# A change to a kernel

A Trainium2 kernel in raw Bass. Each change is traced through the code before it is run; then its result is given, and at the end why.

## The inputs

From the reference program:

~~~python
D_MODEL = 1024
BATCH = 1
SEQ = 512
DEPTH = 1
CHUNK = 64
EPS = 1e-6
N_BRANCH = 2
CONV_DIM = D_MODEL
CONV_WIDTH = 3
SSM_EXPAND = 2
D_SSM = SSM_EXPAND * D_MODEL
SSM_HEAD_DIM = 64
SSM_HEADS = D_SSM // SSM_HEAD_DIM
SSM_GROUPS = 8
SSM_STATE = 128
SSM_CONV_WIDTH = 4
SSM_CONV_DIM = D_SSM + 2 * SSM_GROUPS * SSM_STATE
DT_MIN = 1e-3
DT_MAX = 1e-1
D_FF = 4 * D_MODEL
N_MOD = 6
GRID_W = 64
CTX_LEN = 256
N_MIXERS = 3
D_FF_2 = 4 * D_MODEL
N_DIRS = 2
GLA_HEADS = 4
GLA_DK = D_MODEL // 2
GLA_DV = D_MODEL
GLA_HK = GLA_DK // GLA_HEADS
GLA_HV = GLA_DV // GLA_HEADS
GLA_IN = 2 * GLA_DK + 2 * GLA_DV
GLA_GATE_RANK = 16
GLA_TAU = 16.0
GLA_CHUNK = 64
MLSTM_HEADS = 4
MLSTM_INNER = 2 * D_MODEL
MLSTM_HD = MLSTM_INNER // MLSTM_HEADS
MLSTM_QKV_BLOCK = 4
MLSTM_N_BLOCKS = MLSTM_INNER // MLSTM_QKV_BLOCK
MLSTM_CONV = 4
MLSTM_CHUNK = 64
POOL_WINDOWS = (2, 4, 8, 16)
POOL_GROUP = D_MODEL // len(POOL_WINDOWS)
_drawn_inputs = setup_inputs
def setup_inputs(seed=0):
    out = dict(first_inputs(seed))
    for name, value in second_inputs(seed + 1).items():
        if name != "x":
            out[name + "_2"] = value
    return out
def setup_inputs(seed=0):
    import zlib
    import numpy as np
    out = dict(_drawn_inputs(seed))
    spreads = {}
    factors = {'ssm_conv_b': 8.0,
     'd_skip': 6.867,
     'ssm_norm_w': 3.193,
     'c_ctx_2': 3.812,
     'ada_b_2': 3.274,
     'norm1_g_2': 6.783,
     'norm2_g_2': 19.283,
     'gla_b_a_2': 5.661,
     'gla_g_head_2': 8.0,
     'final_g_2': 7.805}
    for name, (base, spread) in spreads.items():
        noise = np.random.default_rng([zlib.crc32(name.encode()), seed]).standard_normal(out[name].shape)
        drawn = base * np.exp(spread * noise) if base else spread * noise
        out[name] = jnp.asarray(drawn.astype(out[name].dtype))
    for name, factor in factors.items():
        out[name] = (out[name] * factor).astype(out[name].dtype)
    return out
~~~

## The kernel

This version passes the check below. Parts that the changes do not touch are left out, as marked.

~~~python
import concourse.bass as bass
from concourse import mybir
from contextlib import ExitStack
P = 128
D = 1024
T = 512
TC = 256
TA = T + TC
KT = D // P
SSM_GROUPS = 8
HEADS = 32
CH = 128
NCH = T // CH
# ... lines 14 to 87 left out
CCOL, _at = {}, 0
for _n, _w in CONSTS:
    CCOL[_n] = _at
    _at += _w
NCON = _at
# ... lines 93 to 98 left out
def build(nc, xT, ctxT, units, w_dt, w_a1, w_a2, ada1, ada2, params, consts, gconsts, outT):
    f32, f32r, i32 = mybir.dt.float32, mybir.dt.float32r, mybir.dt.int32
    ALU, ACT = mybir.AluOpType, mybir.ActivationFunctionType
    scratch = nc.dram_tensor("decay_rows", (2, HEADS, T), f32, kind="Internal").ap()
    ctx = ExitStack()
    with ctx:
# ... lines 105 to 109 left out
            def take(self, name, shape, dt=f32):
                n = 4
                for s in shape[1:]:
                    n *= s
                t = nc.alloc_sbuf_tensor_at(name, shape, dt, offset=self.at)
                self.at += (n + 31) // 32 * 32
                assert self.at <= self.end, (name, self.at, self.end)
                return t
        def sem(name):
            return ctx.enter_context(nc.semaphore(name))
        keep = Region(base, 7648)
        par = keep.take("par", [P, NPAR])
        con = keep.take("con", [P, NCON])
# ... lines 123 to 137 left out
        RV = ureg.end
# ... lines 139 to 144 left out
        RT = mreg.end
        WORK = end - RT
# ... lines 147 to 157 left out
        sr = Region(RT, WORK)
        pads = sr.take("pads", [P, 2, T + 3])
        bc = sr.take("bc", [P, 2, 2, T])
        xs = sr.take("xs", [P, 2, T])
        YS, ES = sr.at, sr.at + 8192 + 4096
        ys = sr.take("ys", [P, 2, 2, T])
        zs = sr.take("zs", [P, 2, T])
        es = sr.take("es", [P, NCH, 4, CH])
        eac = sr.take("eac", [P, 2, T])
# ... lines 167 to 173 stand in the diff
        slabs = [nc.alloc_sbuf_tensor_at(f"slab{i}", [P, 2 * D], f32, offset=at) for i, at in
                 enumerate([RU + 8192 * i for i in range(4)] + [RV + 40960 + 8192 * i for i in range(3)] + [YS])]
        macc = nc.alloc_sbuf_tensor_at("macc", [P, 2 * D], f32, offset=ES)
        xdt = v14.take("xdt", [P, 2, 256])
        xend = v14.take("xend", [P, 2, 256])
        v14l = Region(RV + 32768 + 14 * 2048, 4096)
# ... lines 180 to 185 stand in the diff
        aring = cr.take("aring", [P, ARING, 512])
        CT = cr.at
        ccx = cr.take("ccx", [P, T + 2])
        ccs = cr.take("ccs", [P, T])
        ct = cr.take("ct", [P, T])
        cy = cr.take("cy", [P, T])
# ... lines 192 to 229 left out
        wa1 = early.take("wa1", [P, KT * P])
        csq = early.take("csq", [P, 2, TC])
        cacc = early.take("cacc", [P, TC])
        crs = early.take("crs", [P, TC])
        psum = [ctx.enter_context(nc.psum_tensor(f"bank{i}", [P, T], f32)) for i in range(8)]
# ... lines 235 to 241 stand in the diff
        epsilons = con[:, CCOL["epsilons"]:CCOL["epsilons"] + 128]
        def pc(name, j=0):
            return par[:, PCOL[name] + j:PCOL[name] + j + 1]
        def pcd(name, j):
            return par[:, bass.ds(PCOL[name] + j, 1)]
        sgs = Region(RV + 8 * 2048, 16384).take("sgs", [P, KT, T])
        w_loaded = [sem(f"w_loaded{i}") for i in range(RAW)]
        w_hi = sem("w_hi")
        w_split = sem("w_split")
        unit_done = sem("unit_done")
        bank_free = [sem(f"bank_free{i}") for i in range(4)]
        in_ld = sem("in_ld"); slab_ld = [sem(f"slab_ld{i}") for i in range(8)]
        x_ld = sem("x_ld")
# ... lines 255 to 275 left out
        def hi_part(act, at, quads):
            act.wait_ge(w_loaded[at % RAW], (quads * 2 + at // RAW + 1) * 16)
            wait(act, unit_done, quads * 4 + at - AHEAD)
            act.activation(whi[:, at % SLOTS, :], wraw[:, at % RAW, :], ACT.Copy).then_inc(w_hi, 1)
# ... lines 280 to 285 left out
        def lo_part(dve, at, quads):
            dve.wait_ge(w_hi, quads * 4 + at + 1)
            dve.tensor_tensor(wlo[:, at % SLOTS, :], wraw[:, at % RAW, :],
                              whi[:, at % SLOTS, :].bitcast(f32), ALU.subtract).then_inc(w_split, 1)
# ... lines 290 to 292 left out
        def split_products(pe, out, hi, lo, rhs_hi, rhs_lo, first, last, tiles_ready=None):
            for k in range(KT):
# ... lines 295 to 299 left out
                mm = pe.matmul(out, wl, rhs_hi(k), start=False, stop=last and k == KT - 1)
            return mm
        def pe_unit(pe, ph, it, k, rhs_hi, rhs_lo, out_i=None, first=True, last=True, tiles_ready=None):
# ... lines 303 to 333 left out
        norm_sem = {s: sem(f"norm_{s}") for s in ("sq", "added", "summed", "rs", "t", "hi", "u")}
        class Norm:
# ... lines 336 to 354 left out
            def root(self, act, mean):
# ... lines 356 to 358 left out
                act.activation(self.rs[:, :n], self.rs[:, :n], ACT.Exp, scale=-0.5).then_inc(norm_sem["rs"], 1)
            def modulate(self, act):
                for j in range(KT if self.hi is not None else 0):
# ... lines 362 to 364 left out
                    for dst in (self.hi(j), nsq[:, j % 2, :self.n]):
                        last = act.activation(dst, nt[:, j % 2, :self.n], ACT.Identity, scale=self.gain(j),
                                              bias=self.shift(j))
                    last.then_inc(norm_sem["hi"], 1)
# ... lines 369 to 384 left out
            def dve(self, dve, rs_ready=None, gain=None):
# ... lines 386 to 401 left out
                for j in range(KT):
                    dve.wait_ge(norm_sem["hi"], self.mods + j + 1)
                    dve.tensor_tensor(self.lo(j), nsq[:, j % 2, :n], self.hi(j).bitcast(f32),
                                      ALU.subtract).then_inc(norm_sem["u"], 1)
# ... lines 406 to 408 left out
        def double_square(act, f, j):
            act.wait_ge(norm_sem["added"], f.adds + j * 2)
            act.activation(nsq[:, 0, :], f.x(j), ACT.Square).then_inc(norm_sem["sq"], 1)
            act.activation(nsq[:, 1, :], f.x(j), ACT.Square, scale=f.gain(j)).then_inc(norm_sem["sq"], 1)
        def double_act(act, f, g):
            act.wait_ge(norm_sem["summed"], f.one + 2)
            act.activation(g.rs[:], g.bank[:], ACT.Ln, scale=1.0 / D, bias=eps_squared)
            act.drain()
            act.activation(g.rs[:], g.rs[:], ACT.Exp, scale=-0.5).then_inc(norm_sem["rs"], 1)
            g.modulate(act)
            act.activation(f.rs[:], f.bank[:], ACT.Ln, scale=1.0 / D, bias=eps)
            act.drain()
            act.activation(f.rs[:], f.rs[:], ACT.Exp, scale=-0.5).then_inc(norm_sem["rs"], 1)
        def double_pool(pool, f, j):
            for i in range(2):
# ... lines 424 to 426 left out
                else:
                    pool.tensor_tensor(nt[:, i, :], nt[:, i, :], nsq[:, i, :], ALU.add).then_inc(norm_sem["added"], 1)
# ... lines 429 to 436 left out
            pe.wait_ge(norm_sem["sq"], f.all + 2 * KT)
            sums(1, lambda i: nsq[:, i, :], False).then_inc(norm_sem["summed"], 2)
        def u_h(k):
            return uhi[:, k, :]
        def u_l(k):
# ... lines 442 to 448 stand in the diff
                wait(pe, S["b_dve"], 4 * g)
            b = psum[4 + c % 2]
            wait(pe, S["m_rdy"], 4 * g + c - 1)
            s = slice(c * CH, (c + 1) * CH)
            pe.matmul(b[:, 384:512], bc[:, par_, 0, s], bc[:, par_, 1, s], start=True, stop=True)
            for q in range(2):
                pe.transpose(b[:, q * 128:(q + 1) * 128], xs[:, q, s], ident)
            pe.transpose(b[:, 256:384], bc[:, par_, 0, s], ident).then_inc(S["pe_a"], 1)
        def pe_b(pe, g, par_, c):
            pe.wait_ge(S["m_rdy"], 4 * g + c + 1)
            wait(pe, S["b_dve"], 4 * g + c)
            if c == 0:
                wait(pe, S["f_ln"], g)
            s = slice(c * CH, (c + 1) * CH)
            for h in range(4):
                mm = pe.matmul(psum[6][(h % 2) * 64:(h % 2) * 64 + 64, (h // 2) * CH:(h // 2 + 1) * CH],
                               xdt[:, c % 2, h * 64:(h + 1) * 64], es[:, c, h, :], start=True, stop=True)
            if c > 0:
                for q in range(2):
                    mm = pe.matmul(psum[6][:, 256 + q * CH:256 + (q + 1) * CH], st[:, q * 128:(q + 1) * 128],
                                   bc[:, par_, 1, s], start=True, stop=True)
            if c < NCH - 1:
                mm = pe.matmul(psum[7][:, 0:256], bT[:, c % 2, :], xend[:, c % 2, :], start=True, stop=True)
            mm.then_inc(S["pe_b"], 1)
        def pe_n(pe, g):
            pe.wait_ge(S["f_add"], g + 1)
            pe.wait_ge(S["b_dve"], 4 * g + 4)
            pe.matmul(psum[6][:], ones, sqs[:, 0, :], start=True, stop=True).then_inc(S["f_pe"], 1)
        def pe_slot(pe, k, g, par_, prev):
            q = 1 - par_
            if prev and k == 0:
                pe_b(pe, g - 1, q, 0)
                pe_a(pe, g - 1, q, 2)
            if prev and k == 1:
                pe_b(pe, g - 1, q, 1)
                pe_a(pe, g - 1, q, 3)
            if prev and k in (2, 3):
                pe_b(pe, g - 1, q, k)
            if prev and k == 5:
                pe_n(pe, g - 1)
            if k in (4, 5) and not tail(g):
                pe_a(pe, g, par_, k - 4)
        def tail(g):
            return isinstance(g, int) and g == SSM_GROUPS
        def act_conv(act, g, par_, k, it, ph, ku):
            wait_unit(act, ph, it, ku)
            dst = conv_dst(par_, k)
            if k >= 2:
                wait(act, S["pe_a"], 4 * g)
                wait(act, S["y_skip"], g)
            wait(act, S["cv_d"], 4 * g + k - 1)
            ps = bank(ph, ku)
            act.activation(dst, ps[:], ACT.Identity, scale=pcd("ssm_w", 96 + 4 * g + k),
                           bias=pcd("ssm_b", 4 * g + k))
            act.activation(pads[:, k % 2, 3:], ps[:], ACT.Copy).then_inc(S["cv_a"], 1)
            act.drain().then_inc(freed(ph, ku), 1)
        def conv_dst(par_, k):
            return bc[:, par_, k, :] if k < 2 else xs[:, k - 2, :]
# ... lines 507 to 519 stand in the diff
                wait_unit(act, ph, it, ku)
                wait(act, S["f_y"], g)
                act.activation(zs[:, k - 4, :], bank(ph, ku)[:], ACT.Silu).then_inc(S["z_s"], 1)
                act.drain().then_inc(freed(ph, ku), 1)
# ... lines 524 to 537 stand in the diff
            dve.wait_ge(S["cv_a"], 4 * g + k + 1)
            dst = conv_dst(par_, k)
            for tap in range(3):
                last = dve.scalar_tensor_tensor(dst, pads[:, k % 2, tap:tap + T], pcd("ssm_w", 32 * tap + 4 * g + k),
                                                dst, ALU.mult, ALU.add)
                if tap < 2:
                    dve.drain()
            last.then_inc(S["cv_d"], 1)
        def per_head(t, c, g):
            return t[:, c, bass.ds(4 * g, 4)].unsqueeze(2).to_broadcast([P, 4, 64])
        def dve_a(dve, g, c):
            dve.wait_ge(S["pe_a"], 4 * g + c + 1)
            wait(dve, S["pe_b"], 4 * g + c - 1)
            b = psum[4 + c % 2]
            x4 = b[:, 0:256].rearrange("p (h f) -> p h f", h=4)
            dve.tensor_tensor(xdt[:, c % 2, :].rearrange("p (h f) -> p h f", h=4), x4, per_head(dtT, c, g), ALU.mult)
            if c < NCH - 1:
# ... lines 555 to 563 stand in the diff
            s = slice(c * CH, (c + 1) * CH)
            y = ys[:, par_, :, s]
            if c > 0:
                dve.wait_ge(S["eac_ld"], 64 * g + 64)
                dve.tensor_tensor(ty[:], psum[6][:, 256:512].rearrange("p (q t) -> p q t", q=2), eac[:, :, s], ALU.mult)
                dve.drain()
                dve.tensor_tensor(y, y, ty[:], ALU.add)
                dve.drain()
            dve.tensor_tensor(y, y, psum[6][:, 0:256].rearrange("p (q t) -> p q t", q=2), ALU.add)
            if c == 0:
                dve.tensor_copy(st[:], psum[7][:, 0:256])
            elif c < NCH - 1:
                s4 = st[:].rearrange("p (h f) -> p h f", h=4)
                dve.tensor_tensor(s4, s4, per_head(decT, c, g), ALU.mult)
                dve.drain()
                dve.tensor_tensor(st[:], st[:], psum[7][:, 0:256], ALU.add)
            dve.drain().then_inc(S["b_dve"], 1)
        def dve_slot(dve, k, g, par_, prev, here):
            if prev:
                q = 1 - par_
# ... lines 584 to 590 left out
                if k == 4:
                    dve_b(dve, g - 1, q, 3)
                    dve.wait_ge(S["z_s"], 2 * g)
                    dve.tensor_tensor(ys[:, q, :, :], ys[:, q, :, :], zs[:], ALU.mult).then_inc(S["f_y"], 1)
            if here and k < 4:
                dve_taps(dve, g, par_, k)
            if k == 5:
                if here:
                    dve.wait_ge(S["cv_s"], 4 * g + 4)
                    for q in range(2):
                        last = dve.tensor_scalar(ys[:, par_, q, :], xs[:, q, :], pcd("d_skip", 2 * g + q), None, ALU.mult)
                    last.then_inc(S["y_skip"], 1)
                    dve.drain()
                    dve_a(dve, g, 0)
                if prev:
                    q_ = 1 - par_
                    dve.wait_ge(S["f_rs"], g)
# ... lines 608 to 610 left out
                    dve.drain().then_inc(S["f_n"], 1)
                if prev:
                    at = bass.ds(2 * g - 2, 2)
                    dve.wait_ge(S["f_hi"], g)
                    dve.tensor_tensor(vlo[:, at, :], ys[:, q_, :, :], vhi[:, at, :].bitcast(f32),
                                      ALU.subtract).then_inc(S["f_fin"], 1)
                    dve.drain()
        def pool_squares(pool, g):
            pool.wait_ge(S["f_sq"], g)
            pool.tensor_tensor(sqs[:, 0, :], sqs[:, 0, :], sqs[:, 1, :], ALU.add).then_inc(S["f_add"], 1)
        def pool_group(pool, g):
            def load(c):
                wait(pool, S["pe_b"], 4 * g - 4 + c + 1)
# ... lines 624 to 645 stand in the diff
                    pool.dma_start(eac[64 * hh:64 * hh + 64, q, :],
                                   scratch[1, bass.ds(4 * g + 2 * q + hh, 1), :].rearrange("a t -> (a t)").partition_broadcast(64)
                                   ).then_inc(S["eac_ld"], 16)
            if not (isinstance(g, int) and g == 0):
                pool_squares(pool, g)
        def x_tile(j):
            return xr[:, bass.ds(j, 1), :].rearrange("p a t -> p (a t)")
# ... lines 653 to 655 left out
        N2 = {n: sem(n) for n in ("x2_ld", "cc_a", "cc_x", "cc_y", "cc_h", "cc_l", "cg_a", "co_d", "mh", "ml", "wo_d", "ada_ld0", "ada_ld1", "ada_ld2", "ada_ld3", "ada_used", "ada_read", "ada_mod", "r_h", "r_l", "dn_d", "out_st")}
# ... lines 657 to 661 left out
        G = {n: sem(n) for n in ("xc_ld", "gcon_ld", "c_sq", "c_add", "c_sum", "c_rs", "c_u", "uc_h", "uc_l",
# ... lines 663 to 673 left out
        def ada_load(pool, laps, src, col0, ks, steps):
            def step(it):
                for n, k in enumerate(ks):
                    wait(pool, N2["ada_used"], it * len(ks) + (laps - 1) * ARING + n + 1)
                    pool.dma_start(aring[:, n % ARING, :], src[k * P:(k + 1) * P, bass.ds(it * 512 + col0, 512)]
                                   ).then_inc(N2[f"ada_ld{n % ARING}"], 16)
            run(pool, steps, step, peel_first=laps == 0)
        def ada_piece(dve, laps, it, ks, n, accs):
            k, per = ks[n], len(ks) // ARING
            dve.wait_ge(N2[f"ada_ld{n % ARING}"], it * (16 * per) + (laps + n // ARING + 1) * 16)
            for ccol, acc0 in accs:
                acc = aacc[:, bass.ds(it * 512 + acc0, 512)]
                w, c = aring[:, n % ARING, :], c_act[:, ccol + k:ccol + k + 1]
                if k == 0:
                    last = dve.tensor_scalar(acc, w, c, None, ALU.mult)
                else:
                    last = dve.scalar_tensor_tensor(acc, w, c, acc, ALU.mult, ALU.add)
            last.then_inc(N2["ada_used"], 1)
# ... lines 692 to 698 left out
        def ada_dve(dve, n, parts):
            dve.wait_ge(N2["ada_read"], n)
            for dst, src, count, bias in parts:
                dve.tensor_tensor(mod[:, dst:dst + count], psum[7][:, 256 + src:256 + src + count],
                                  par[:, bias:bias + count], ALU.add)
# ... lines 704 to 717 left out
        def mlp_up_dve(dve, ph, done, beside=lambda it, k: None):
            def step(it):
                for k in range(4):
# ... lines 721 to 723 left out
                    dve.tensor_tensor(vlo[:, at, :].rearrange("p a t -> p (a t)"), hq[:, k % 2, :],
                                      vhi[:, at, :].rearrange("p a t -> p (a t)").bitcast(f32),
                                      ALU.subtract).then_inc(N2["r_l"], 1)
# ... lines 727 to 758 left out
        def out_hi(act, ph, square, before=lambda: None):
# ... lines 760 to 845 left out
        def values_act(act, h, pair):
# ... lines 847 to 851 left out
            act.activation(vt[:, h % 2, 2 * pair:2 * pair + 2, :], gla_bank(use)[:].rearrange("p (i v) -> p i v", i=2),
                           ACT.Copy).then_inc(G["v_a"], 1)
# ... lines 854 to 860 left out
        def keys_ctx_act(act, h):
            act.wait_ge(unit_done, GLA0 + k_at(h) + 1)
            act.activation(kf[:, :TC], gla_bank(k_use(h) + 1)[:, :TC], ACT.Copy).then_inc(G["k_a"], 1)
            act.drain().then_inc(gla_freed(k_use(h) + 1), 1)
        def queries_act(act, h):
            act.wait_ge(unit_done, GLA0 + q_at(h) + 1)
            wait(act, G["zl"], 2 * h)
            act.activation(qf[:], gla_bank(q_use(h))[:], ACT.Copy, scale=float(P) ** -0.5).then_inc(G["q_a"], 1)
# ... lines 869 to 883 left out
        def gate_act(act, h, d):
            bias = pc("b_a", h + 4 * d)
# ... lines 886 to 894 left out
            act.activation(ez[d][:], ez[d][:], ACT.Ln, bias=1.0).then_inc(G["za"], 1)
# ... lines 896 to 912 left out
        def decay_act(act, h, d):
            act.wait_ge(G["zb"], 2 * h + d + 1)
            act.activation(gld[:, h % 2, d, :], glb[:, d, :], ACT.Exp, scale=1.0 / TAU)
            act.activation(ez[d][:], ez[d][:], ACT.Exp, scale=-1.0 / TAU).then_inc(G["ex"], 1)
            act.activation(ki[h % 2][:, d, :], zz[d][:, TC:], ACT.Exp, scale=-1.0 / TAU)
            act.activation(qd[h % 2][:, d, :], zz[d][:, TC:], ACT.Exp, scale=1.0 / TAU).then_inc(G["exq"], 1)
# ... lines 919 to 968 left out
        def att_dve(dve, h, p):
# ... lines 970 to 980 left out
            dve.tensor_tensor(atts[:, p, :], am[:, 0, :], am[:, 1, :], ALU.add).then_inc(G["att_d"], 1)
# ... lines 982 to 1016 left out
        def states_dve(dve, h, i):
            dve.wait_ge(G["st_p"], 6 * h + i + 1)
            for d in range(2):
# ... lines 1020 to 1023 left out
                else:
                    dve.scalar_tensor_tensor(gst[:, d, :], gst[:, d, :], gld[:, h % 2, d, 12 + r:13 + r], new,
                                             ALU.mult, ALU.add).then_inc(G["st_d"], 1)
# ... lines 1027 to 1038 left out
        def out_root_act(act, h):
# ... lines 1040 to 1043 left out
            act.activation(ors[:], ors[:], ACT.Exp, scale=-0.5).then_inc(G["o_rs"], 1)
# ... lines 1045 to 1055 left out
        def out_hi_act(act, h):
            act.wait_ge(G["r_m"], 2 * h + 2)
            dst = ohl[h][0][:] if h < 3 else uhi[:, 0:2, :]
            act.activation(dst, og[h % 3][:], ACT.Copy).then_inc(G["o_hi"], 1)
# ... lines 1060 to 1077 left out
        def down1b_act(act, square):
            for u in range(16):
# ... lines 1080 to 1089 left out
                if u == 11:
                    act.wait_ge(G["wa1_ld"], 16)
                    act.activation(wa1h[:], wa1[:], ACT.Copy).then_inc(G["wa1_h"], 1)
                if u == 14:
# ... lines 1094 to 1097 left out
                    act.activation(crs[:], crs[:], ACT.Exp, scale=-0.5).then_inc(G["c_rs"], 1)
            for j in (6, 7):
                square(j, 0)
        def down1b_dve(dve, b2):
            for u in range(16):
# ... lines 1103 to 1111 left out
                if u == 12:
                    dve.wait_ge(G["wa1_h"], 1)
                    dve.tensor_tensor(wa1l[:], wa1[:], wa1h[:].bitcast(f32), ALU.subtract).then_inc(G["wa1_l"], 1)
# ... lines 1115 to 1223 left out
        def gla_start_act(act):
            act.wait_ge(G["c_u"], KT)
            act.activation(uch[:], xc[:], ACT.Copy).then_inc(G["uc_h"], 1)
# ... lines 1227 to 1300 left out
        def gla_start_dve(dve):
            lo_part(dve, GLA0 + 3, 0)
            dve.wait_ge(G["uc_h"], 1)
            dve.tensor_tensor(ucl[:], xc[:], uch[:].bitcast(f32), ALU.subtract).then_inc(G["uc_l"], 1)
# ... lines 1305 to 1382 left out
        def _(sp):
            sp.dma_start(par[:], params).then_inc(in_ld, 16)
            sp.dma_start(con[:], consts).then_inc(in_ld, 16)
# ... lines 1386 to 1390 left out
            sp.dma_start(dw[:], w_dt).then_inc(S["dw_ld"], 16)
# ... lines 1392 to 1410 left out
        def _(pool):
            pool.memset(pads[:, :, 0:3], 0.0).then_inc(S["pad0"], 1)
            norm_a.pool(pool)
            pool.wait_ge(S["scr_st"], 32)
            pool.wait_ge(S["dt_done"], 1)
# ... lines 1416 to 1419 left out
            pool.wait_ge(S["f_fin"], SSM_GROUPS)
# ... lines 1421 to 1433 left out
            def gates(h):
                wait(pool, G["z_d"], h * 2)
                for d in range(2):
                    pool.dma_start(wa2c[32 * d:32 * d + 16, :], w_a2[d, :, bass.ds(h * P, P)]).then_inc(G["wa2_ld"], 16)
            gates(0)
            def context_sum(j):
# ... lines 1440 to 1442 left out
                else:
                    pool.tensor_tensor(cacc[:], cacc[:], csq[:, j % 2, :], ALU.add).then_inc(G["c_add"], 1)
# ... lines 1445 to 1460 left out
        def _(act):
            act.wait_ge(in_ld, 32)
            act.activation(c_act[:], par[:, PCOL["c"]:PCOL["c"] + 24], ACT.Silu).then_inc(S["cact"], 1)
            def before_modulation():
                act.wait_ge(S["dw_ld"], 16)
                act.activation(dwh[:], dw[:], ACT.Copy).then_inc(S["dw_hi"], 1)
                act.activation(nega[:], pc("a_log"), ACT.Exp).then_inc(S["dt_nega"], 1)
# ... lines 1468 to 1472 left out
            act.wait_ge(S["dt_ps"], 1)
            act.activation(dx[:], psum[4][:], ACT.Identity, bias=pc("dt_bias"))
# ... lines 1475 to 1477 left out
            act.activation(de[:], de[:], ACT.Exp, scale=-1.0).then_inc(S["dt_e"], 1)
            act.wait_ge(S["dt_w"], 1)
            act.activation(dl[:], dd[:], ACT.Ln).then_inc(S["dt_ln"], 1)
            act.wait_ge(S["dt_ac"], 1)
            act.dma_start(scratch[0], dac[0:HEADS, :]).then_inc(S["scr_st"], 16)
            act.activation(dea[:], dac[:], ACT.Exp).then_inc(S["dt_ea"], 1)
            act.wait_ge(S["dt_ea"], 1)
            act.dma_start(scratch[1], dea[0:HEADS, :]).then_inc(S["scr_st"], 16)
# ... lines 1486 to 1498 stand in the diff
                for k in range(6):
                    split_hi(act, ph, it, k0 + k)
                    act_slot(act, k, g, par_, prev, it, ph, k0 + k, True)
            def ssm2(it):
                ssm(it, "ssm", 0, it * 2 + 1, 1, True)
# ... lines 1504 to 1514 left out
            act.wait_ge(S["f_fin"], SSM_GROUPS)
            act.dma_start(xr[:], xT.rearrange("(k p) t -> p k t", p=P)).then_inc(N2["x2_ld"], 16)
            only_hi(act, "ssm_out")
            def conv(it):
                for k in range(4):
                    split_hi(act, "conv", it, k)
                    wait_unit(act, "conv", it, k)
                    if k == 0:
                        wait(act, N2["cc_x"], it)
                        act.activation(ccs[:], bank("conv", 0)[:], ACT.Copy).then_inc(N2["cc_a"], 1)
                        act.drain().then_inc(freed("conv", 0), 1)
                    if k == 3:
                        at = bass.ds(it, 1)
# ... lines 1528 to 1530 left out
                        act.activation(vhi[:, at, :].rearrange("p a t -> p (a t)"), cy[:], ACT.Copy).then_inc(N2["cc_h"], 1)
# ... lines 1532 to 1535 left out
            def conv_out(it):
                for k in range(4):
                    split_hi(act, "conv_out", it, k)
                    act.wait_ge(N2["co_d"], it * 4 + k + 1)
                    act.activation(uhi[:, bass.ds(it * 4 + k, 1), :], mg[:, bass.ds(it * 4 + k, 1), :],
                                   ACT.Copy).then_inc(N2["mh"], 1)
# ... lines 1542 to 1557 left out
            norm_m.act(act, first=KT)
            mlp_up_act(act, "up2a", 32)
            only_hi(act, "down2a")
            mlp_up_act(act, "up2b", 48)
            out_hi(act, "down2b", ready_square(norm_f2, N2["dn_d"], 8))
            norm_f2.act(act, first=KT)
# ... lines 1564 to 1569 stand in the diff
                if k == 0:
                    dve.tensor_scalar(macc[:], slabs[k][:], c_act[:, k:k + 1], None, ALU.mult)
                else:
                    last = dve.scalar_tensor_tensor(macc[:], slabs[k][:], c_act[:, k:k + 1], macc[:], ALU.mult, ALU.add)
                if k < KT - 1:
                    dve.drain()
            last.then_inc(S["mod_acc"], 1)
            dve.wait_ge(S["dw_hi"], 1)
            dve.tensor_tensor(dwl[:], dw[:], dwh[:].bitcast(f32), ALU.subtract).then_inc(S["dw_lo"], 1)
            dve.wait_ge(S["mod_ps"], 1)
            dve.tensor_tensor(mod[:, 0:16], psum[7][:, 256:272], par[:, PCOL["b_ada"]:PCOL["b_ada"] + 16], ALU.add)
            dve.drain()
            dve.scalar_tensor_tensor(g1s[:, 0:8], mod[:, 8:16], 1.0, par[:, PCOL["ln1"]:PCOL["ln1"] + 8],
                                     ALU.add, ALU.mult)
# ... lines 1584 to 1588 left out
            dve.wait_ge(S["dt_e"], 1)
            dve.tensor_scalar(dd[:], de[:], 1.0, None, ALU.add).then_inc(S["dt_w"], 1)
            dve.drain()
            dve.reciprocal(dr[:], dd[:])
            dve.tensor_scalar(dac[:], dd[:], -1.0, None, ALU.add)
            dve.drain()
            dve.tensor_tensor(de[:], de[:], dac[:], ALU.subtract)
            dve.drain()
            dve.tensor_tensor(de[:], de[:], dr[:], ALU.mult)
            dve.wait_ge(S["dt_ln"], 1)
            dve.drain()
            dve.tensor_tensor(de[:], de[:], dl[:], ALU.add)
            dve.drain()
            dve.scalar_tensor_tensor(dd[:], dx[:], 0.0, de[:], ALU.max, ALU.add)
            dve.wait_ge(S["dt_nega"], 1)
            dve.drain()
            dve.tensor_scalar(dr[:], dd[:], nega[:], -1.0, ALU.mult, ALU.mult)
# ... lines 1606 to 1612 stand in the diff
            dve.drain()
            dve.wait_ge(S["pad0"], 1)
            def ssm(it, ph, k0, g, par_, prev):
                for k in range(6):
                    split_lo(dve, ph, it, k0 + k)
                    dve_slot(dve, k, g, par_, prev, True)
# ... lines 1619 to 1630 left out
            def ssm_out(it):
                for k in range(4):
                    split_lo(dve, "ssm_out", it, k)
                    if k % 2:
                        m = mg[:, bass.ds(it * 2 + k // 2, 1), :].rearrange("p a t -> p (a t)")
# ... lines 1636 to 1640 left out
            def conv(it):
                for k in range(4):
# ... lines 1643 to 1645 left out
                    if k == 1:
# ... lines 1647 to 1652 left out
                        for tap in range(2):
                            dve.scalar_tensor_tensor(ct[:], ccx[:, tap:tap + T], pcd("conv_w", it + 8 * tap), ct[:],
                                                     ALU.mult, ALU.add)
# ... lines 1656 to 1661 left out
                    if k == 3:
                        at = bass.ds(it, 1)
                        dve.wait_ge(N2["cc_h"], it + 1)
                        dve.tensor_tensor(vlo[:, at, :].rearrange("p a t -> p (a t)"), cy[:],
                                          vhi[:, at, :].rearrange("p a t -> p (a t)").bitcast(f32),
                                          ALU.subtract).then_inc(N2["cc_l"], 1)
# ... lines 1668 to 1672 left out
            def conv_out(it):
                for k in range(4):
                    at = bass.ds(it * 4 + k, 1)
# ... lines 1676 to 1680 left out
                    dve.tensor_tensor(m, m, ct[:], ALU.add).then_inc(N2["co_d"], 1)
                    dve.drain()
                    dve.wait_ge(N2["mh"], it * 4 + k + 1)
                    dve.tensor_tensor(ulo[:, at, :].rearrange("p a t -> p (a t)"), m,
                                      uhi[:, at, :].rearrange("p a t -> p (a t)").bitcast(f32),
                                      ALU.subtract).then_inc(N2["ml"], 1)
# ... lines 1687 to 1690 left out
            dve.scalar_tensor_tensor(g1s[:, 8:16], mod[:, 32:40], 1.0, par[:, PCOL["ln2"]:PCOL["ln2"] + 8],
                                     ALU.add, ALU.mult)
            dve.wait_ge(N2["x2_ld"], 16)
            dve.drain()
            def w_o(it):
                for k in range(4):
                    at = bass.ds(it * 4 + k, 1)
# ... lines 1698 to 1700 left out
                    dve.scalar_tensor_tensor(x, bank("w_o", k)[:], mod[:, bass.ds(it * 4 + 16 + k, 1)], x,
                                             ALU.mult, ALU.add).then_inc(N2["wo_d"], 1)
# ... lines 1703 to 1720 left out
            def gla_o(it):
                for k in range(4):
                    x = xr[:, bass.ds(it * 4 + k, 1), :].rearrange("p a t -> p (a t)")
                    split_lo(dve, "gla_o", it, k)
                    wait_unit(dve, "gla_o", it, k)
                    dve.scalar_tensor_tensor(x, bank("gla_o", k)[:], mod[:, bass.ds(it * 4 + 64 + k, 1)], x,
                                             ALU.mult, ALU.add).then_inc(G["go_d"], 1)
# ... lines 1728 to 1736 left out
        def _(pe):
            pe.wait_ge(in_ld, 32)
            norm_a.pe(pe)
            pe.wait_ge(S["mod_acc"], 1)
            for j in range(16):
                mm = pe.matmul(psum[7][:, 256 + j:257 + j], macc[:, j * P:(j + 1) * P], ones[:, 0:1], start=True, stop=True)
            mm.then_inc(S["mod_ps"], 1)
            pe.wait_ge(S["dw_lo"], 1)
            pe_first_units(pe, "ssm0", norm_a.ready, 1, (psum[4], dwh, dwl, S["dt_ps"]))
            def ssm(it, ph, k0, g, par_, prev):
                for k in range(6):
                    if prev or k > 0:
                        pe_unit(pe, ph, it, k0 + k, u_h, u_l)
                    if not prev and k == 1:
                        pe.wait_ge(S["dt_ac"], 1)
                        for a, src in ((0, dd), (1, dac)):
                            for c in range(NCH):
                                mm = pe.transpose(psum[5][:, a * 128 + c * 32:a * 128 + c * 32 + 32],
                                                  src[0:HEADS, c * CH:(c + 1) * CH], ident[0:HEADS, 0:HEADS])
# ... lines 1756 to 1762 stand in the diff
                    pe_slot(pe, k, g, par_, prev)
            def ssm2(it):
                ssm(it, "ssm", 0, it * 2 + 1, 1, True)
                ssm(it, "ssm", 6, it * 2 + 2, 0, True)
            ssm(0, "ssm0", 0, 0, 0, False)
# ... lines 1768 to 1773 left out
            pe.wait_ge(S["f_fin"], SSM_GROUPS)
            def ssm_out(it):
                for k in range(4):
                    half = k % 2
                    pe_unit(pe, "ssm_out", it, k, lambda t: v_h(t + 8 * half), lambda t: v_l(t + 8 * half),
                            out_i=k // 2, first=half == 0, last=half == 1)
# ... lines 1780 to 1838 left out
def packed_params(i):
# ... lines 1840 to 1844 left out
    bias = np.asarray(i["ssm_conv_b"][0])
# ... lines 1846 to 1862 left out
def constants():
# ... lines 1864 to 1866 left out
    last = np.zeros((P, P), f)
    last[P - 1] = 1.0
    con = [np.eye(P, dtype=f), np.ones((P, P), f), last, np.where(t >= s, 0.0, -1e30).astype(f),
# ... lines 1870 to 1875 left out
    return np.concatenate(con, axis=1), np.concatenate(gcon, axis=1)
def kernel(**inputs):
# ... lines 1878 to 1886 left out
    con, gcon = constants()
# ... lines 1888 to 1907 left out
~~~

## The check

Each version is built for the chip and then run in the instruction-level simulator with its race detector on. The run must end, and the outputs must be finite and agree with the reference within bounds. A version can fail by a data race, a semaphore race, a deadlock, NaN or inf, wrong values, a read of memory that it has not written, or a refusal by the build. The simulator fills memory that was never written with NaN and refuses most reads of bytes that still belong to an earlier tile.

## Change 1, to the kernel above

~~~diff
--- before.py
+++ after.py
@@ -167,7 +167,7 @@
         sqs = sr.take("sqs", [P, 2, T])
         srs = sr.take("srs", [P, T])
         dtT = sr.take("dtT", [P, NCH, HEADS])
-        acT = sr.take("acT", [P, NCH, HEADS])
+        nacT = sr.take("nacT", [P, NCH, HEADS])
         endT = sr.take("endT", [P, NCH, HEADS])
         decT = sr.take("decT", [P, NCH, HEADS])
         v14 = Region(RV + 14 * 2048, 4096)
@@ -180,6 +180,7 @@
         bT = v14l.take("bT", [P, 2, CH])
         st = v14l.take("st", [P, 256])
         ty = v14l.take("ty", [P, 2, CH])
+        msc = v14l.take("msc", [P, 2, CH])
         cr = Region(RT, WORK)
         xr = cr.take("xr", [P, KT, T])
         aacc = cr.take("aacc", [P, 4096])
@@ -235,7 +236,7 @@
         ident = con[:, CCOL["ident"]:CCOL["ident"] + 128]
         ones = con[:, CCOL["ones"]:CCOL["ones"] + 128]
         last_row = con[:, CCOL["last_row"]:CCOL["last_row"] + 128]
-        causal_add = con[:, CCOL["causal_add"]:CCOL["causal_add"] + 128]
+        causal = con[:, CCOL["causal_add"]:CCOL["causal_add"] + 128]
         resets = con[:, CCOL["resets"]:CCOL["resets"] + 512]
         eps = con[:, CCOL["eps"]:CCOL["eps"] + 1]
         eps_squared = con[:, CCOL["eps_squared"]:CCOL["eps_squared"] + 1]
@@ -442,7 +443,7 @@
             return ulo[:, k, :]
         norm_a = Norm(0, 0, lambda j: x0[:, j, :], T, lambda j: g1s[:, j:j + 1], lambda j: mod[:, j:j + 1],
                       u_h, u_l, psum[6])
-        S = {n: sem(n) for n in ("cact", "mod_ps", "mod_acc", "dw_ld", "dw_hi", "dw_lo", "dt_ps", "dt_e", "dt_w", "dt_ln", "dt_ac", "dt_ea", "scr_st", "dt_tp", "dt_tok", "dt_last", "dt_lastd", "dt_done", "dt_nega", "pad0", "cv_a", "cv_d", "cv_s", "y_skip", "z_s", "e_ld0", "e_ld1", "e_ld2", "e_ld3", "e_seg", "e_exp", "eac_ld", "pe_a", "dt_dec", "m_rdy", "pe_b", "b_dve", "f_y", "f_sq", "f_add", "f_pe", "f_ln", "f_rs", "f_n", "f_hi", "f_fin")}
+        S = {n: sem(n) for n in ("cact", "mod_ps", "mod_acc", "dw_ld", "dw_hi", "dw_lo", "dt_ps", "dt_e", "dt_w", "dt_ln", "dt_ac", "dt_ea", "scr_st", "dt_tp", "dt_tok", "dt_last", "dt_lastd", "dt_done", "dt_nega", "pad0", "cv_a", "cv_d", "cv_s", "y_skip", "z_s", "e_ld0", "e_ld1", "e_ld2", "e_ld3", "e_exp", "causal", "eac_ld", "pe_a", "dt_dec", "m_rdy", "pe_b", "b_dve", "f_y", "f_sq", "f_add", "f_pe", "f_ln", "f_rs", "f_n", "f_hi", "f_fin")}
         def pe_a(pe, g, par_, c):
             pe.wait_ge(S["cv_s"], 4 * g + 4)
             if c == 0:
@@ -507,13 +508,14 @@
         def act_silu(act, g, par_, k):
             act.wait_ge(S["cv_d"], 4 * g + k + 1)
             act.activation(conv_dst(par_, k), conv_dst(par_, k), ACT.Silu).then_inc(S["cv_s"], 1)
+        def act_exponentials(act, g, c):
+            act.wait_ge(S[f"e_ld{c}"], 16 * g + 16)
+            for h in range(4):
+                last = act.activation(es[:, c, h, :], es[:, c, h, :], ACT.Exp, bias=nacT[:, c, bass.ds(4 * g + h, 1)])
+            last.then_inc(S["e_exp"], 1)
         def act_slot(act, k, g, par_, prev, it, ph, ku, here):
-            if 1 <= k <= 3 and here:
+            if 1 <= k <= 4 and here:
                 act_silu(act, g, par_, k - 1)
-            if k == 4 and here:
-                act_silu(act, g, par_, 3)
-                act.wait_ge(S["e_seg"], 4 * g + NCH - 1)
-                act.activation(es[:, :NCH - 1], es[:, :NCH - 1], ACT.Exp).then_inc(S["e_exp"], 1)
             if here and k < 4:
                 act_conv(act, g, par_, k, it, ph, ku)
             if here and k >= 4:
@@ -524,14 +526,20 @@
             if k == 4 and prev:
                 act.wait_ge(S["f_y"], g)
                 act.activation(sqs[:], ys[:, 1 - par_, :, :], ACT.Square).then_inc(S["f_sq"], 1)
+            if k == 5:
+                act.preload_act_table_set("natural_log_exp_and_others")
             if k == 5 and here:
-                act.wait_ge(S["e_seg"], 4 * g + NCH)
-                act.activation(es[:, NCH - 1], es[:, NCH - 1], ACT.Exp).then_inc(S["e_exp"], 1)
+                act_exponentials(act, g, 0)
+                act_exponentials(act, g, 1)
             if k == 5 and prev:
                 act.wait_ge(S["f_pe"], g)
                 act.activation(srs[:], psum[6][:], ACT.Ln, scale=1.0 / 256, bias=eps)
                 act.drain().then_inc(S["f_ln"], 1)
                 act.activation(srs[:], srs[:], ACT.Exp, scale=-0.5).then_inc(S["f_rs"], 1)
+            if k == 5 and here:
+                act_exponentials(act, g, 2)
+                act_exponentials(act, g, 3)
+            if k == 5 and prev:
                 act.wait_ge(S["f_n"], g)
                 act.activation(vhi[:, bass.ds(2 * g - 2, 2), :], ys[:, 1 - par_, :, :], ACT.Copy).then_inc(S["f_hi"], 1)
         def dve_taps(dve, g, par_, k):
@@ -555,9 +563,11 @@
                 dve.tensor_tensor(xend[:, c % 2, :].rearrange("p (h f) -> p h f", h=4), x4, per_head(endT, c, g),
                                   ALU.mult)
                 dve.tensor_copy(bT[:, c % 2, :], b[:, 256:384])
-            dve.wait_ge(S["e_exp"], 2 * g + (2 if c == NCH - 1 else 1))
-            dve.tensor_tensor(es[:, c, :, :], es[:, c, :, :],
-                              b[:, 384:512].unsqueeze(1).to_broadcast([P, 4, CH]), ALU.mult)
+            dve.wait_ge(S["e_exp"], 4 * g + c + 1)
+            dve.tensor_tensor(msc[:, c % 2, :], b[:, 384:512], causal, ALU.mult)
+            dve.drain()
+            dve.scalar_tensor_tensor(es[:, c, :, :], es[:, c, :, :], 1.0,
+                                     msc[:, c % 2, :].unsqueeze(1).to_broadcast([P, 4, CH]), ALU.min, ALU.mult)
             dve.drain().then_inc(S["m_rdy"], 1)
         def dve_b(dve, g, par_, c):
             dve.wait_ge(S["pe_b"], 4 * g + c + 1)
@@ -624,22 +634,8 @@
                 pool.dma_start(es[:, c, :, :],
                                scratch[0, bass.ds(4 * g, 4), c * CH:(c + 1) * CH].partition_broadcast(P)
                                ).then_inc(S[f"e_ld{c}"], 16)
-            def exponents(c):
-                pool.wait_ge(S[f"e_ld{c}"], 16 * g + 16)
-                pool.tensor_tensor(es[:, c, :, :], es[:, c, :, :],
-                                   causal_add.unsqueeze(1).to_broadcast([P, 4, CH]), ALU.add)
-                pool.drain()
-                pool.tensor_tensor(es[:, c, :, :], es[:, c, :, :],
-                                   acT[:, c, bass.ds(4 * g, 4)].unsqueeze(2).to_broadcast([P, 4, CH]),
-                                   ALU.subtract).then_inc(S["e_seg"], 1)
-            load(0)
-            load(1)
-            exponents(0)
-            load(2)
-            exponents(1)
-            load(3)
-            exponents(2)
-            exponents(3)
+            for c in range(NCH):
+                load(c)
             wait(pool, S["b_dve"], 4 * g)
             for hh in range(2):
                 for q in range(2):
@@ -1486,13 +1482,13 @@
             act.wait_ge(S["dt_tp"], 1)
             tp = psum[5][:].rearrange("p (a c h) -> p a c h", a=4, c=NCH)
             act.activation(dtT[:], tp[:, 0, :, :], ACT.Copy)
-            act.activation(acT[:], tp[:, 1, :, :], ACT.Copy)
+            act.activation(nacT[:], tp[:, 1, :, :], ACT.Copy, scale=-1.0)
             act.drain().then_inc(S["dt_tok"], 1)
             act.wait_ge(S["dt_last"], 1)
-            act.activation(decT[:], psum[4][:, 0:128].rearrange("p (c h) -> p c h", c=NCH), ACT.Exp
-                           ).then_inc(S["dt_dec"], 1)
+            act.activation(decT[:], psum[4][:, 0:128].rearrange("p (c h) -> p c h", c=NCH), ACT.Exp,
+                           scale=-1.0).then_inc(S["dt_dec"], 1)
             act.wait_ge(S["dt_lastd"], 1)
-            act.activation(endT[:], endT[:], ACT.Exp)
+            act.activation(endT[:], endT[:], ACT.Exp, scale=-1.0)
             act.drain().then_inc(S["dt_lastd"], 1)
             act.wait_ge(S["pad0"], 1)
             def ssm(it, ph, k0, g, par_, prev):
@@ -1564,6 +1560,7 @@
         @block.vector
         def _(dve):
             dve.wait_ge(in_ld, 32)
+            dve.tensor_scalar(causal, causal, -0.5, None, ALU.is_ge)
             dve.wait_ge(S["cact"], 1)
             for k in range(KT):
                 dve.wait_ge(slab_ld[k], 16)
@@ -1606,7 +1603,7 @@
             dve.drain()
             dve.tensor_tensor_scan(dac[:], resets, dr[:], 0.0, ALU.mult, ALU.add).then_inc(S["dt_ac"], 1)
             dve.wait_ge(S["dt_dec"], 1)
-            dve.tensor_tensor(endT[:], psum[4][:, 0:128].rearrange("p (c h) -> p c h", c=NCH), acT[:],
+            dve.tensor_tensor(endT[:], psum[4][:, 0:128].rearrange("p (c h) -> p c h", c=NCH), nacT[:],
                               ALU.subtract).then_inc(S["dt_lastd"], 1)
             dve.wait_ge(S["dt_lastd"], 2)
             dve.tensor_tensor(endT[:], endT[:], dtT[:], ALU.mult).then_inc(S["dt_done"], 1)
@@ -1756,7 +1753,7 @@
                         mm.then_inc(S["dt_tp"], 1)
                     if not prev and k == 2:
                         pe.wait_ge(S["dt_tok"], 1)
-                        pe.matmul(psum[4][:, 0:128], last_row, acT[:].rearrange("p c h -> p (c h)"),
+                        pe.matmul(psum[4][:, 0:128], last_row, nacT[:].rearrange("p c h -> p (c h)"),
                                   start=True, stop=True).then_inc(S["dt_last"], 1)
                     if not prev and k == 4:
                         pe.wait_ge(S["dt_done"], 1)
~~~

### Trace

1. The diff in order.
 - acT becomes nacT, same [P, 4, 32] size.
 - msc [P, 2, 128] joins v14l.
 - causal_add is renamed causal.
 - S loses e_seg and gains causal.
 - act_exponentials is new: one Exp per head with bias nacT, e_exp +1 per chunk.
 - act_slot: silu runs for k 1..4, a table preload sits at k 5, exponentials 0 and 1 go before the norm root, and 2 and 3 after it.
 - dve_a waits e_exp 4g+c+1, masks the scores into msc, then does min 1.0 and multiply.
 - pool_group loses `exponents` and keeps its loads.
 - The start code negates nacT, decT and endT carry scale=-1.0, and DVE turns the mask into 0/1.
 - The dt_last matmul reads nacT.

2. Space in v14l. `Region(RV + 32768 + 14 * 2048, 4096)` holds bT 2*128*4 = 1024, st 256*4 = 1024, ty 1024 and now msc 1024. The sum is 4096, every piece is a multiple of 32, and the test is `self.at <= self.end`. It fits with zero bytes to spare, taking the second argument as the size, as the other regions use it.

3. Does msc sit on bytes that someone else uses in this phase? The region ends at RV+65536. The slab over its last part starts at RV+40960+16384 and is read by DVE in the modulation sum, long before dve_a. If vlo follows vhi at RV+32768, as the name v14l suggests, the region is vlo tiles 14 and 15. `vlo[:, at, :]` reaches those only at g = 8 in the tail, on DVE, after dve_a(7,3) and its drain. Closed by DVE order and drains.

4. Signs. dr = dd * nega * -1 is negative, since nega = exp(a_log), and dac is its running sum within chunks. nacT = -ac through `ACT.Copy, scale=-1.0`, a form queries_act also uses. psum[4] holds -ac_last, and decT = exp(-1 * that) = exp(ac_last). endT = -ac_last + ac_s, then exp with scale -1 gives exp(ac_last - ac_s). es is loaded with ac_t, and bias -ac_s gives exp(ac_t - ac_s). All agree with the old formulas.

5. Bias shape. `nacT[:, c, bass.ds(4 * g + h, 1)]` is [P, 1], with last index 4*7+3 = 31 < 32. nacT is written by ACT and drained before dt_tok, so ACT's own read is safe.

6. The mask. The constant is 0 for t >= s and -1e30 otherwise; `is_ge -0.5` gives 1 and 0. DVE writes it after in_ld 32, so the con DMA has landed. Pool was the printed reader of these columns, and that code is gone. The other printed slices of con (ident, ones, last_row, resets, eps, eps_squared, epsilons) use other columns. The Trainium skill's page on VectorE says program order alone does not make a same-engine read-after-write safe. Here the `dve.drain()` calls in the slab loop and many instructions lie between, so the unused S["causal"] leaves nothing open. The semaphore count stays equal.

7. Overflow. For t < s, ac_t - ac_s is positive, and over 128 steps exp could reach inf. Does it spread? The instruction computes min(es, 1.0) first, so inf becomes 1, then multiplies by msc = 0 and gives 0. No inf*0 is formed. For t >= s the exponent is at most 0, so min changes nothing. The intermediate es may hold inf; no consumer other than this DVE instruction reads it before replacement. Whether the simulator objects to a transient inf is not shown.

8. Operands. The msc product takes one PSUM and one SBUF input, satisfying the single-PSUM-input rule. After a drain, scalar_tensor_tensor takes es and msc from SBUF, both starting at partition 0, with shapes [P,4,128] against a zero-step broadcast. msc slot c%2 is reused two chunks later, after more drains.

9. Counting e_exp. Group 0 gives 1, 2, 3, 4, and dve_a(0,0) waits 1. Group 3 chunk 2 makes 15, and the wait is 12+2+1 = 15. Group 7 chunk 3 gives 32, wait 32. There is one incrementing engine. The increment hangs on the fourth head's activation; the Trainium skill's PSUM page calls the ScalarE queue strict FIFO, and engine updates fire on completion, so the first three heads are covered too.

10. es hazards now that pool no longer waits e_ld. Load c of group g+1 waits pe_b 4g+c+1. pe_b(g,c) waits m_rdy 4g+c+1, which follows DVE's es write, which follows e_exp, which follows ACT's e_ld wait. So the DMA cannot overwrite es early, and e_ld{c} never has two DMAs in flight. ACT waits 16g+16, the full increment. The es bytes overlap macc at first, but pool still waits scr_st 32 and dt_done before group 0, after mod_ps had freed macc.

11. Could the new ACT order hang? At k 5, g = 1: exponentials 0 and 1 need pe_b 1 and 2, from PE slots 0 and 1. The f_pe wait needs pool_squares, which follows loads through pe_b 4 (PE slot 3) and b_dve 4 (DVE slot 4), plus f_sq from ACT slot 4. pe_n needs those same two. DVE slot 5 needs only e_exp 5 for dve_a(1,0), already given, then f_rs. Exponentials 2 and 3 need e_ld2 and e_ld3, issued before the squares. f_n then comes from DVE after f_rs. No cycle. At g = 0 only the loads are needed. In the tail, here is false and no exponentials run.

12. psum[4 + c%2]: the score read moves to the msc product, still before m_rdy, and pe_a(c+2) waits m_rdy 4g+c+1. pe_a(g,0) and pe_a(g,1) wait 4g-1 and 4g. No bank overlap is opened. eac still waits b_dve 4g, so dve_b of the old group has read it.

13. The preload at k 5 comes after the Silu of zs, ahead of Exp and Ln. The Trainium skill's ScalarE page says natural_log_exp_and_others holds both. Whether the builder accepts that call is not printed; the name matches a set that exists. Later Silu uses need their own load, which that page says the back end normally places.

14. Weighing: arithmetic, counts, space and waits all close. The riskiest new access is ACT's in-place Exp over DMA-loaded es, closed by `act.wait_ge(S[f"e_ld{c}"], 16 * g + 16)` and the pe_b chain. Transient inf and the preload call remain as the doubts. The forecast is a pass.

Verdict before the run: it passes the check (chance of passing: 77 in 100).

### Result

The version produced NaN or inf.

~~~text
NonfiniteError: dt.float32@es_85_set+256:[[2048, 128], [1, 128]]_acted has 3695 nonfinite elements, 22.552490234375%
~~~

## Trying a fix

The message names es at offset 256 with row 2048, which is chunk 0, head 2, as an activation's output. Of its 128 x 128 elements, 3695 are nonfinite (22.55%), fewer than the 8128 with t < s. `act_exponentials` writes exp(ac_t - ac_s) there. ac falls with t, so for t < s the exponent is positive, and past about 88 fp32 overflows. Step 7 saw this inf but relied on DVE's later `ALU.min`; the check stops at the ACT write. The line that set it off is `ACT.Exp, bias=nacT[...]` over unmasked es. The exponent has to be capped at 0 before Exp. Relu of ac_s - ac_t, then Exp with scale -1.0, does so on ACT without bringing Pool back. That bias is +ac_s, so the stored sign turns back, and with it the decT and endT scales.

~~~diff
--- before.py
+++ after.py
@@ -168,5 +168,5 @@
         srs = sr.take("srs", [P, T])
         dtT = sr.take("dtT", [P, NCH, HEADS])
-        nacT = sr.take("nacT", [P, NCH, HEADS])
+        acT = sr.take("acT", [P, NCH, HEADS])
         endT = sr.take("endT", [P, NCH, HEADS])
         decT = sr.take("decT", [P, NCH, HEADS])
@@ -512,6 +512,8 @@
             act.wait_ge(S[f"e_ld{c}"], 16 * g + 16)
             for h in range(4):
-                last = act.activation(es[:, c, h, :], es[:, c, h, :], ACT.Exp, bias=nacT[:, c, bass.ds(4 * g + h, 1)])
-            last.then_inc(S["e_exp"], 1)
+                act.activation(es[:, c, h, :], es[:, c, h, :], ACT.Relu, scale=-1.0,
+                               bias=acT[:, c, bass.ds(4 * g + h, 1)])
+            act.drain()
+            act.activation(es[:, c, :, :], es[:, c, :, :], ACT.Exp, scale=-1.0).then_inc(S["e_exp"], 1)
         def act_slot(act, k, g, par_, prev, it, ph, ku, here):
             if 1 <= k <= 4 and here:
@@ -1483,11 +1485,11 @@
             tp = psum[5][:].rearrange("p (a c h) -> p a c h", a=4, c=NCH)
             act.activation(dtT[:], tp[:, 0, :, :], ACT.Copy)
-            act.activation(nacT[:], tp[:, 1, :, :], ACT.Copy, scale=-1.0)
+            act.activation(acT[:], tp[:, 1, :, :], ACT.Copy)
             act.drain().then_inc(S["dt_tok"], 1)
             act.wait_ge(S["dt_last"], 1)
-            act.activation(decT[:], psum[4][:, 0:128].rearrange("p (c h) -> p c h", c=NCH), ACT.Exp,
-                           scale=-1.0).then_inc(S["dt_dec"], 1)
+            act.activation(decT[:], psum[4][:, 0:128].rearrange("p (c h) -> p c h", c=NCH), ACT.Exp
+                           ).then_inc(S["dt_dec"], 1)
             act.wait_ge(S["dt_lastd"], 1)
-            act.activation(endT[:], endT[:], ACT.Exp, scale=-1.0)
+            act.activation(endT[:], endT[:], ACT.Exp)
             act.drain().then_inc(S["dt_lastd"], 1)
             act.wait_ge(S["pad0"], 1)
@@ -1604,5 +1606,5 @@
             dve.tensor_tensor_scan(dac[:], resets, dr[:], 0.0, ALU.mult, ALU.add).then_inc(S["dt_ac"], 1)
             dve.wait_ge(S["dt_dec"], 1)
-            dve.tensor_tensor(endT[:], psum[4][:, 0:128].rearrange("p (c h) -> p c h", c=NCH), nacT[:],
+            dve.tensor_tensor(endT[:], psum[4][:, 0:128].rearrange("p (c h) -> p c h", c=NCH), acT[:],
                               ALU.subtract).then_inc(S["dt_lastd"], 1)
             dve.wait_ge(S["dt_lastd"], 2)
@@ -1754,5 +1756,5 @@
                     if not prev and k == 2:
                         pe.wait_ge(S["dt_tok"], 1)
-                        pe.matmul(psum[4][:, 0:128], last_row, nacT[:].rearrange("p c h -> p (c h)"),
+                        pe.matmul(psum[4][:, 0:128], last_row, acT[:].rearrange("p c h -> p (c h)"),
                                   start=True, stop=True).then_inc(S["dt_last"], 1)
                     if not prev and k == 4:
~~~

Relu gives at least 0, so Exp with scale -1.0 stays within 0 to 1, and for t >= s the value is unchanged. The drain orders the four Relu writes before the Exp read. e_exp still rises by one per chunk, and no wait or space total changes. Risks are Relu's place in the preloaded table set, which the Trainium skill's ScalarE page supports, and a second fault hidden behind the early stop. A pass is likely. Chance of passing: 85 in 100.

The patched version passed the check.

The run confirms that with the exponent held at or below 0 before Exp, every check passes; the patched version was not run on a chip. The patch cures the fault and adds no wait on another engine. It gives up the negated table `nacT` and spends one more activation and a drain per chunk. The later `ALU.min` with 1.0 is now redundant. The try said that the exponent "has to be capped at 0", which is stricter than needed: any cap from 0 up to below about 88 keeps the Exp finite. The patch does keep inf out of `es`, but if the min clamps inf as written, the product after it is 0 for the masked pairs with or without the patch. No other printed place needs mending.

## Why change 1 failed

The deciding rule is that a nonfinite activation result is refused even if a later instruction clamps it; it comes from the message. Before the change, `causal_add` put -1e30 on the pairs with t < s ahead of Exp, so they gave 0. On a chip the code's min would probably turn inf into 1 before the product with 0, so likely only the checker objects; not run.

The trace in hindsight. Step 7 had the right place and let it go. It wrote that "exp could reach inf", then closed on "no consumer other than this DVE instruction reads it before replacement" and "Whether the simulator objects to a transient inf is not shown". The stated check fails a version by "NaN or inf" and does not limit that to the outputs, so an intermediate inf in `es` had to be weighed as a failure. Step 14 kept it only as a doubt. Its claim that the arithmetic closes fits the final product, where min and mask give 0, but not the activation's own output for the masked pairs, and its forecast of a pass was wrong.

The size was not estimated either. With nothing bounding ac_t - ac_s above, and up to 127 decay steps between a pair, the overflow threshold of about 88 was the number to test. The exact decay inputs are not printed, so the count could not be derived, but the loss of the bound could.

Step 3 placed `vlo` by its likely address, which no printed line fixes. Step 11 said that DVE slot 5 "needs only e_exp 5" before f_rs. At g = 1 that slot also waits for `cv_s` 8, and `dve_a` for `pe_a` 5 and `pe_b` 3. These come from ACT slot 4 and from PE slots 4 and 2, so the step's answer of no cycle stands.

The sign, count and space checks of steps 2, 4 and 9 hold, and the patched version passed with the preload call that step 14 also doubted.

To carry over. When a mask or clamp moves from before an Exp to after it, bound the exponent over the masked elements too, because this checker refuses inf in the activation's own output. An algebraic clamp afterwards does not help there.
